# A change to a kernel

A Trainium2 kernel in Tile. Each change is traced through the code before it is run; then its result is given, and at the end why.

## The inputs

From the reference program:

~~~python
D_MODEL = 1024
BATCH = 1
SEQ = 512
DEPTH = 1
CHUNK = 64
EPS = 1e-6
D_A = D_MODEL
CONV_A = 3
D_B = D_MODEL
LRU_HEADS = 16
LRU_BW = D_B // LRU_HEADS
CONV_B = 4
LRU_C = 8.0
D_C = D_MODEL
RWKV_HEAD = 64
RWKV_HEADS = D_C // RWKV_HEAD
R_W = 64
R_A = 64
R_V = 32
R_G = 128
LNX_EPS = RWKV_HEAD * 1e-5
D_FF = 4 * D_MODEL
N_BRANCH = 3
COLS_A = 3 * D_A
COLS_B = 2 * D_B
COLS_GATE = N_BRANCH * D_MODEL
COLS_C = 3 * D_C + R_W + R_A + R_G
N_IN = COLS_A + COLS_B + COLS_GATE + COLS_C
DEPTH_2 = 2
GRID_W = 64
Q_BLOCK = 128
ROPE_THETA = 10000.0
MLA_HEADS = 8
MLA_Q_LORA = 512
MLA_KV_LORA = 256
MLA_NOPE = 64
MLA_ROPE = 32
MLA_V = 64
GQA_Q_HEADS = 8
GQA_KV_HEADS = 2
GQA_HEAD_DIM = 64
DIFF_HEADS = 8
DIFF_QK = 64
DIFF_V = 2 * DIFF_QK
REL_BUCKETS = 32
REL_MAX_DIST = 128
MOE_GROUPS = 4
MOE_EXPERTS_PER_GROUP = 8
MOE_EXPERTS = MOE_GROUPS * MOE_EXPERTS_PER_GROUP
MOE_TOP_K = 2
MOE_HIDDEN = 512
MOE_BLOCK = 128
AB_IN = sum(AB_SPLITS)
C_OUT = DIFF_HEADS * DIFF_V
def setup_inputs(seed=0):
    out = dict(first_inputs(seed))
    for name, value in second_inputs(seed + 1).items():
        if name != "x":
            out[name + "_2"] = value
    return out
def setup_inputs(seed=0):
    import zlib
    import numpy as np
    out = dict(_drawn_inputs(seed))
    spreads = {}
    factors = {'merge_b': 8.0,
     'lru_conv_b': 5.93,
     'lru_ba': 8.0,
     'lru_bi': 8.0,
     'rwkv_w2': 8.0,
     'rwkv_a0': 3.889,
     'rwkv_a2': 3.914,
     'rwkv_kk': 3.74,
     'rwkv_ka': 3.554,
     'rwkv_lnx_g': 3.142,
     'rwkv_lnx_b': 8.0,
     'norm_mix_2': 8.0,
     'norm_ffn_2': 4.076,
     'ab_q_a_norm_2': 8.0,
     'ab_w_qb_2': 3.135,
     'ab_kv_a_norm_2': 8.0,
     'ab_mla_qn_2': 8.0,
     'ab_mla_kn_2': 8.0,
     'ab_gqa_qn_2': 8.0,
     'ab_gqa_kn_2': 8.0,
     'c_qn_2': 8.0,
     'c_kn_2': 8.0,
     'c_lam_q1_2': 6.641,
     'c_lam_k1_2': 3.791,
     'c_lam_q2_2': 5.016,
     'c_lam_k2_2': 200.0,
     'c_subln_2': 8.0,
     'moe_b_group_2': 5.707,
     'moe_b_expert_2': 7.805}
    for name, (base, spread) in spreads.items():
        noise = np.random.default_rng([zlib.crc32(name.encode()), seed]).standard_normal(out[name].shape)
        drawn = base * np.exp(spread * noise) if base else spread * noise
        out[name] = __import__('jax').numpy.asarray(drawn.astype(out[name].dtype))
    for name, factor in factors.items():
        out[name] = (out[name] * factor).astype(out[name].dtype)
    return out
~~~

## The kernel

This version passes the check below. Parts that the changes do not touch are left out, as marked.

~~~python
import math
from contextlib import ExitStack
import numpy as np
import concourse.bass as bass
import concourse.tile as tile
from concourse import mybir
F32 = mybir.dt.float32
F32R = mybir.dt.float32r
I32 = mybir.dt.int32
AF = mybir.ActivationFunctionType
ALU = mybir.AluOpType
AX = mybir.AxisListType
PSUM = bass.MemoryType.PSUM
DRAM = bass.MemoryType.DRAM
P = 128
T = 512
D = 1024
NJ = D // P
# ... lines 19 to 37 left out
def lay_out_first(i):
# ... lines 39 to 45 left out
    for t in range(4):
        vec[f"cb{t}"] = g("lru_conv_w")[0, t]
# ... lines 48 to 87 left out
class Ctx:
    pass
def split3(nc, hi, lo, full, eng_lo=None):
    nc.scalar.activation(hi, full, AF.Copy)
    (eng_lo or nc.vector).tensor_tensor(lo, full, hi.bitcast(F32), op=ALU.subtract)
# ... lines 93 to 111 left out
def weights(nc, K):
    while len(K.got) < 2 and K.plan:
        src, gate = K.plan.pop(0)
# ... lines 115 to 123 left out
        split3(nc, wh, wl, raw)
        K.got.append((wh, wl))
    return K.got.pop(0)
# ... lines 127 to 133 left out
def channels(nc, K, ps, xn, gain, shift=None, tmp=None):
    for k in range(NJ):
        pt = to_channels(nc, K, ps, xn, k)
        if shift is None:
            nc.scalar.activation(K.hh[:, k], pt, AF.Copy, scale=gain(k))
            nc.vector.scalar_tensor_tensor(K.hl[:, k], pt, gain(k), K.hh[:, k].bitcast(F32), op0=ALU.mult, op1=ALU.subtract)
        else:
# ... lines 141 to 143 left out
            nc.gpsimd.tensor_scalar(K.hl[:, k], t, 1.0, shift(k), op0=ALU.mult, op1=ALU.add)
        yield
def need(K, k):
    while K.chunks is not None and K.n_chunks <= k + AHEAD:
        if next(K.chunks, 0) == 0:
# ... lines 149 to 152 left out
def first_block(tc, K, d, stage=9, dbg=None):
# ... lines 154 to 168 left out
    hh, hl = K.hh, K.hl
# ... lines 170 to 178 left out
    V = lambda n, j: pv[:, VI[n] * NJ + j: VI[n] * NJ + j + 1]
# ... lines 180 to 242 left out
    def dense(idx, name):
        assert order.pop(0) == idx
# ... lines 245 to 247 left out
        for k in range(NJ):
            need(K, k)
            mm3(nc, o, wh[:, k], wl[:, k], hh[:, k], hl[:, k], k == 0, k == NJ - 1)
# ... lines 251 to 254 left out
    def step():
        for e in list(sides):
            e[1] -= 1
            if e[1] <= 0:
                n = next(e[0], -1)
# ... lines 260 to 275 left out
    for out, h, g in ((xz, slice(0, 64), slice(64, P)), (xa, slice(64, P), slice(0, 64))):
# ... lines 277 to 284 left out
    split3(nc, xgh, xgl, xg)
# ... lines 286 to 293 left out
    def wpart(src, name):
# ... lines 295 to 298 left out
        split3(nc, h, lo, t)
        return h, lo
    def low_rank(o, src, name, x, h):
        wh, wl = wpart(src, name)
        nc.tensor.matmul(o, wh, x, start=True, stop=False)
        nc.tensor.matmul(o, wl[h], x[h], start=False, stop=True, tile_position=(h.start, 0))
# ... lines 305 to 319 left out
    def rkv(j, st):
# ... lines 321 to 328 left out
        low_rank(z, d["w2"][:, j * P:(j + 1) * P], "w2", xz, slice(0, 64))
# ... lines 330 to 332 left out
        low_rank(az, d["a2"][:, j * P:(j + 1) * P], "a2", xa, slice(64, P))
# ... lines 334 to 362 left out
        def rest():
# ... lines 364 to 375 left out
            yield 4
# ... lines 377 to 382 left out
            for hb in range(2):
                if hb:
                    yield
                pm = psx.tile([P, 8, 2 * L], F32, tag="x", name="pm")
                for c8 in range(8):
                    if c8 == 4:
                        yield
                    c = hb * 8 + c8
                    for h in range(2):
                        q = slice(64 * h, 64 * h + 64)
                        nc.tensor.matmul(pm[q, c8], bk[q, c].rearrange("p a l -> p (a l)"),
                                         ar[q, :, c], start=True, stop=True,
                                         tile_position=(64 * h, 64 * h))
                nc.vector.tensor_tensor(MT[:, hb * 8:hb * 8 + 8], pm, mask.unsqueeze(1).to_broadcast([P, 8, 2 * L]), op=ALU.mult)
            for h in range(2):
                q = slice(64 * h, 64 * h + L)
                nc.sync.dma_start(st["ad"][jj, h].rearrange("c s t -> s c t"), MT[q, :, 0:L])
            yield
            for hb in range(2):
                if hb:
                    yield
                pb = psx.tile([P, 8, 64], F32, tag="x", name="pb")
                for c8 in range(8):
                    if c8 == 4:
                        yield
                    c = hb * 8 + c8
                    for h in range(2):
                        q = slice(64 * h, 64 * h + 64)
                        nc.tensor.matmul(pb[q, c8], bk[q, c].rearrange("p a l -> p (a l)"), ident[q, q], start=True, stop=True,
                                         tile_position=(64 * h, 64 * h))
                nc.scalar.activation(BK[:, hb * 8:hb * 8 + 8], pb, AF.Copy)
            yield
            for hb in range(2):
                if hb:
                    yield
                pb = psx.tile([P, 8, 64], F32, tag="x", name="pvt")
                for c8 in range(8):
                    if c8 == 4:
                        yield
                    c = hb * 8 + c8
                    for h in range(2):
                        q = slice(64 * h, 64 * h + 64)
                        o = slice(64 * h + 32, 64 * h + 64)
                        nc.tensor.matmul(pb[o, c8], vs[q, c * L:(c + 1) * L], cen[q, q], start=True, stop=True,
                                         tile_position=(64 * h, 64 * h + 32))
                for h in range(2):
                    o = slice(64 * h + 32, 64 * h + 64)
                    nc.scalar.activation(st["vz"][o, hb * 8:hb * 8 + 8, jj], pb[o], AF.Copy)
            yield
# ... lines 432 to 436 left out
            yield
            MV = rk.tile([P, 2, 4, 64], F32, tag="MV", name="MV", bufs=2)
            pb = [psx.tile([P, 4, 64], F32, tag="x", name="pmv") for _ in range(2)]
            for g in range(4):
                if g == 2:
                    yield
                for c4 in range(4):
                    c = 4 * g + c4
                    for h in range(2):
                        o2 = slice(64 * h + 32, 64 * h + 64)
                        nc.tensor.matmul(pb[h][32 * c4:32 * c4 + 32, g], MT[o2, c, 0:L], st["vz"][o2, c, jj], start=True, stop=True,
                                         tile_position=(64 * h + 32, 32 * c4))
# ... lines 449 to 456 left out
        def then():
            yield from rest()
            if jj == NB - 1:
                side(batch(j // NB))
        side(then())
# ... lines 462 to 464 left out
        at = tp.tile([2 * n, L, L], F32, tag="at", name="at", bufs=1)
# ... lines 466 to 488 left out
    def apply_solved(st):
        for jj in range(NB):
            if jj:
                yield
            TT, AM, MV, MT = (st[n][jj] for n in ("TT", "AM", "MV", "MT"))
            for c4 in range(4):
                if c4:
                    yield
                r = slice(32 * c4, 32 * c4 + 32)
                pt = psx.tile([P, 4, 96], F32, tag="x", name="pta")
                for g in range(4):
                    for h in range(2):
                        q, o = slice(64 * h, 64 * h + 64), slice(64 * h, 64 * h + 32)
                        nc.tensor.matmul(pt[q, g, 0:L], AM[r, g, q], TT[r, h, g], start=True, stop=True, tile_position=(32 * c4, 64 * h))
                        nc.tensor.matmul(pt[o, g, L:], TT[r, h, g], MV[r, h, g], start=True, stop=True, tile_position=(32 * c4, 64 * h))
                nc.vector.tensor_copy(MT[:, c4:NCH:4, 0:L], pt[:, :, 0:L])
                for h in range(2):
                    o = slice(64 * h, 64 * h + 32)
                    nc.scalar.activation(st["vz"][o, c4:NCH:4, jj], pt[o, :, L:], AF.Copy)
    def chain(st):
        Vz = st["vz"]
        u0 = None
        ys = [psx.tile([P, T], F32, tag="y", name="y") for _ in range(NB)]
        heads = [(jj, h, slice(64 * h, 64 * h + 64)) for jj in range(NB) for h in range(2)]
        for c in range(NCH):
            uv = Vz[:, c]
            if c:
                for jj, h, q in heads:
                    nc.tensor.matmul(psr[64 * h:64 * h + 32, 0, jj], st["MT"][jj][q, c, 0:L], u0[q, jj], start=True, stop=True,
                                     tile_position=(64 * h, 64 * h))
                uv = tp.tile([P, NB, 64], F32, tag="uv", name="uv")
                nc.vector.tensor_tensor(uv, psr[:, 0], Vz[:, c], op=ALU.add)
            if c < NCH - 1:
                for jj, h, q in heads:
                    nc.tensor.matmul(psr[q, 1, jj], st["BK"][jj][q, c], uv[q, jj], start=True, stop=True,
                                     tile_position=(64 * h, 64 * h))
# ... lines 525 to 531 left out
            for jj, h, q in heads:
                oo = ys[jj][q, c * L:(c + 1) * L]
                if c:
                    nc.tensor.matmul(oo, u0[q, jj], st["ar"][jj][q, 1, c], start=True, stop=False, tile_position=(64 * h, 64 * h))
                nc.tensor.matmul(oo, uv[q, jj], st["MT"][jj][q, c, L:], start=c == 0, stop=True, tile_position=(64 * h, 64 * h))
# ... lines 537 to 539 left out
    def rwkv_out(j, st, y):
# ... lines 541 to 544 left out
        yield 2
        rb = head_sums(sq, blk2m, 64 * 1e-5, ALU.add)
        yield 4
# ... lines 548 to 554 left out
        yield
        while j not in m_d:
            yield
        m_ = reload_m(j)
        while j not in gc:
            yield
        nc.vector.scalar_tensor_tensor(ysb, gc.pop(j), 1.0, ysb, op0=ALU.add, op1=ALU.mult)
        nc.gpsimd.tensor_tensor(m_, m_, ysb, op=ALU.add)
        m_t[j] = m_
        if j < NJ - 2:
            nc.sync.dma_start(dm[j], m_)
    dm = K.dram.tile([NJ, P, T], F32, name="dm")
    def reload_m(j):
        m_ = wtile("m")
        nc.sync.dma_start(m_, dm[j])
        return m_
# ... lines 571 to 574 left out
    def lru(j, u, r_):
# ... lines 576 to 588 left out
        for _ in range(3):
# ... lines 590 to 598 left out
        yield
    def abg(j):
# ... lines 601 to 620 left out
        for t in range(3):
            nc.vector.scalar_tensor_tensor(u, xb[:, t:t + T], V(f"cb{t}", j), u, op0=ALU.mult, op1=ALU.add)
# ... lines 623 to 634 left out
        m_ = wtile("m")
        nc.vector.scalar_tensor_tensor(m_, t, 1.0, ya, op0=ALU.add, op1=ALU.mult)
        if dbg and "qa" in dbg:
            nc.sync.dma_start(dbg["qa"][j], m_)
# ... lines 639 to 642 left out
        nc.gpsimd.tensor_tensor(m_, m_, hb, op=ALU.add)
        nc.sync.dma_start(dm[j], m_)
# ... lines 645 to 651 left out
    def batch(b):
        st = sts[b]
        solve(st)
        yield 32
        yield from apply_solved(st)
        yield
        ys = chain(st)
        yield 30
        for j in range(NB):
            side(rwkv_out(NB * b + j, st, ys[j]))
            yield 4
# ... lines 663 to 673 left out
    while sides:
        step()
    for j, (tag, shape, bufs) in enumerate([("AM", [P, 4, P], 2)] * 2 + [("MV", [P, 2, 4, 64], 2)] * 2 + [("wc", [P, NCH, L + 1], 1), ("wi", [P, NCH, L + 1], 1)]):
# ... lines 677 to 682 left out
    for j in range(NJ):
        nc.scalar.activation(hh[:, j], m_t[j], AF.Copy, scale=0.5)
        nc.vector.scalar_tensor_tensor(hl[:, j], m_t[j], 0.5, hh[:, j].bitcast(F32), op0=ALU.mult, op1=ALU.subtract)
# ... lines 686 to 706 left out
    def tick():
# ... lines 708 to 710 left out
        for _ in range(1 + n_tick[0] % 2):
            next(side, None)
# ... lines 713 to 715 left out
    def rows_product(w, n, lhs, first_row=0, accs=(psa, psa), done=None):
        for half in range(2):
            acc = [accs[half].tile([P, T], F32, tag="acc" if accs[half] is psa else "mm", name="acc") for _ in range(4)]
            for i in range(n // 2):
                wh, wl = weights(nc, K)
                tick()
                for b in range(4):
                    t = slice(b * P, (b + 1) * P)
                    for q in range(2):
                        ah, al = lhs(2 * i + q)
                        c = slice(q * T, (q + 1) * T)
# ... lines 727 to 750 left out
    rows_product(d["w_out"], NJ, lambda k: (hh[:, k], hl[:, k]), accs=(ps, psa), done=scaled)
# ... lines 752 to 754 left out
    def up(g):
        gh = gp.tile([P, G, T], F32R, tag="gh", name="gh")
        gl = gp.tile([P, G, T], F32R, tag="gl", name="gl")
        for q in range(G):
# ... lines 759 to 761 left out
            for k in range(NJ):
                need(K, k)
                c = slice(k * P, (k + 1) * P)
                mm3(nc, o, wh[:, c], wl[:, c], hh[:, k], hl[:, k], k == 0, k == NJ - 1)
# ... lines 766 to 768 left out
            split3(nc, gh[:, q], gl[:, q], r)
        return gh, gl
    s1, s2 = sums(K, "x"), sums(K, "z")
    def final(b, half):
        c = slice(half * T, (half + 1) * T)
# ... lines 774 to 788 left out
    for g in range(4):
        nxt = up(g + 1) if g < 3 else None
        if g == 3:
            for _ in side:
                pass
# ... lines 794 to 797 left out
    if "ada_w" in d:
        for _ in mod_channels(nc, K, ps, xn, 0, 0, xnp):
            pass
# ... lines 801 to 818 left out
def lay_out_second(i):
# ... lines 820 to 828 left out
    mq, mk, gq, gk = (g(f"ab_{n}")[0] for n in ("mla_qn", "mla_kn", "gqa_qn", "gqa_kn"))
# ... lines 830 to 832 left out
    rot = np.concatenate([mq[64:], mk[64:]] + [np.concatenate([v[32 * a:32 * a + 32] for v in (gq, gq, gk)]) for a in range(2)])
# ... lines 834 to 846 left out
def ada(tc, K, d, tp, ps):
# ... lines 848 to 860 left out
    for l in range(2):
        mod = K.cg.tile([P, 6, NJ], F32, name=f"mod{l}")
        for q in range(6):
            acc = tp.tile([P, D], F32, tag="adac", name="adac", bufs=2)
            for k in range(NJ):
                yield
# ... lines 867 to 872 left out
            for h in range(2):
                if h:
                    yield
# ... lines 876 to 919 left out
def tok_product(nc, K, psa, n, kper, nk, lhs, done=None):
    acc = [psa.tile([P, T], F32, tag="acc", name="acc")[:, :n] for _ in range(4)]
    for i in range(nk // kper):
        wh, wl = weights(nc, K)
        for b in range(4):
            t = slice(b * P, (b + 1) * P)
            for q in range(kper):
                k = i * kper + q
                ah, al = lhs(k)
                c = slice(q * n, (q + 1) * n)
# ... lines 930 to 938 left out
def residual(nc, K, psa, x, lhs, ss, side):
    n_ = [0]
    for half in range(2):
        c = slice(half * T, (half + 1) * T)
# ... lines 943 to 949 left out
def scores(nc, S, qT, kT, rows, t):
    kw = dict(tile_position=(rows.start, 0)) if rows.stop - rows.start <= 64 else {}
# ... lines 952 to 954 left out
def pipeline(n, stages):
    last = max(lag for lag, _ in stages)
# ... lines 957 to 960 left out
def attention_ab(tc, K, d, dbg=None):
# ... lines 962 to 974 left out
    hlhs = lambda k: (K.hh[:, k], K.hl[:, k])
# ... lines 976 to 1084 left out
    def ahead(n):
# ... lines 1086 to 1097 left out
    def soft(n):
        u, b = n // 4, n % 4
        S = pss.tile([P, T], F32, tag="S", name="S")
        scores(nc, S, qTs[u], kTs[u], slice(64 * (u % 2), 64 * (u % 2) + 64) if u < 8 else slice(0, 96), slice(b * P, (b + 1) * P))
# ... lines 1102 to 1119 left out
    def values(n):
# ... lines 1121 to 1124 left out
        for k in range(4):
            for i in range(2):
                v = vg[:, k, j // 2] if j < 4 else va[:, k, 2 * (j - 4) + i]
                nc.tensor.matmul(o[64 * i:64 * i + 64], v, PTs[2 * j + i][:, k], start=k == 0, stop=k == 3, tile_position=(0, 64 * i))
        j = (j + 4) % 8
        nc.scalar.activation(K.hh[:, j], o, AF.Copy)
        nc.vector.tensor_tensor(K.hl[:, j], o, K.hh[:, j].bitcast(F32), op=ALU.subtract)
    pipeline(64, [(0, ahead), (0, soft), (0, side), (3, turn), (4, values)])
# ... lines 1133 to 1139 left out
def finish_mixer(tc, K, l, lhs):
    nc = tc.nc
    open_moe(tc, K, l)
    with tc.tile_pool(name=f"psao{l}", bufs=4, space=PSUM, reuse_waits="tile") as psa, \
            tc.tile_pool(name=f"pslo{l}", bufs=1, space=PSUM, reuse_waits="tile") as psl:
# ... lines 1145 to 1147 left out
NE = 32
CAP = 64
FIXED = 4
MORE = 27
BIG = 1.0e6
def moe_constants():
    tri = (np.arange(P)[:, None] < np.arange(P)[None, :]).astype(np.float32) - 1
    reset = np.tile((np.arange(4 * NE) % 4 != 0).astype(np.float32)[None], (P, 1))
# ... lines 1156 to 1158 left out
    e64 = np.tile(64 * np.arange(NE, dtype=np.float32)[None], (P, 1))
    return dict(mo_t=np.ascontiguousarray(np.concatenate([tri, im8, e64, reset], 1)), mo_c=np.ascontiguousarray(np.concatenate([iota, sp], 1)))
def lay_out_moe(i):
# ... lines 1162 to 1164 left out
    for l in range(2):
        w = np.concatenate([g("moe_w_group")[l], g("moe_w_expert")[l].transpose(1, 0, 2).reshape(D, NE)], 1)
        w = np.concatenate([w, np.zeros((D, 28), w.dtype)], 1)
        wr.append(w.reshape(NJ, P, 64).transpose(1, 0, 2))
        br.append(np.concatenate([g("moe_b_group")[l], g("moe_b_expert")[l].reshape(NE)]))
    return dict(mo_wr=np.ascontiguousarray(np.stack(wr)), mo_br=np.ascontiguousarray(np.stack(br)),
                moe_w_up=g("moe_w_up"), moe_w_down=g("moe_w_down"))
def open_moe(tc, K, l):
    nc, d = tc.nc, K.d
    K.es_moe, K.es_ew = ExitStack(), ExitStack()
    K.cm = cm = K.es_moe.enter_context(tc.tile_pool(name=f"cm{l}", bufs=1, reuse_waits="tile"))
    K.ew = K.es_ew.enter_context(tc.tile_pool(name=f"ew{l}", bufs=K.new, reuse_waits="tile"))
# ... lines 1177 to 1181 left out
def router(nc, K, l, ps):
    mc, wr, br = K.moe
    V, S_ = nc.vector, nc.scalar
# ... lines 1185 to 1187 left out
    pl = [ps.tile([P, 4, 36], F32, tag="pl", name="pl", bufs=2) for _ in range(3)]
    part = K.cm.tile([P, 4, 36], F32, name="part")
    K.logits = le, lg = K.cm.tile([P, 4, NE], F32, name="le"), K.cm.tile([P, 4, 4], F32, name="lg")
# ... lines 1191 to 1198 left out
        V.tensor_tensor(br, br, o, op=ALU.add)
        V.tensor_tensor(wr, wr, gain.unsqueeze(2).to_broadcast([P, NJ, 64]), op=ALU.mult)
# ... lines 1201 to 1208 left out
    def mult(half, b):
        o = pl[half + b // 3 if half else 0][:, b]
        if half:
            nc.tensor.matmul(o, K.ident, part[:, b], start=True, stop=False)
        for k in range(4):
            nc.tensor.matmul(o, turned[b][:, k], wr[:, 4 * half + k, 0:36], start=half == 0 and k == 0, stop=k == 3)
        if half == 0 and b == 3:
            V.tensor_copy(part, pl[0])
# ... lines 1217 to 1241 left out
def moe(tc, K, d, l, dbg=None):
# ... lines 1243 to 1246 left out
    cm, ew = K.cm, K.ew
# ... lines 1248 to 1251 left out
    px = pool(f"px{l}", 2, space=PSUM, side="left")
    pu = pool(f"pu{l}", 1, space=PSUM, side="left")
    pd = pool(f"pd{l}", 1, space=PSUM, side="left")
    gk = pool(f"gk{l}", 2)
    t1 = pool1(f"mt{l}")
    V, G_, S_ = nc.vector, nc.gpsimd, nc.scalar
    mc, wr, br = K.moe
    iota, sp = mc[:, :256], mc[:, 256:272]
    mt = t1.tile([P, P + 8 + 5 * NE], F32, name="mt")
    nc.sync.dma_start(mt, d["mo_t"])
    tri, im8, e64, reset = mt[:, :P], mt[:, P:P + 8], mt[:, P + 8:P + 8 + NE], mt[:, P + 8 + NE:]
    gain, shift, wg = K.router
    hhv = K.hh.rearrange("p k t -> p (k t)").rearrange("p (b f) -> p b f", f=D)
    hlv = K.hl.rearrange("p k t -> p (k t)").rearrange("p (b f) -> p b f", f=D)
# ... lines 1266 to 1271 left out
    for b in range(4):
        for h in range(2):
            c = slice(h * T, (h + 1) * T)
            if b < 2:
                G_.tensor_scalar(hhv[:, b, c], x[:, b, c], rr[b], 0.0, op0=ALU.mult, op1=ALU.add)
# ... lines 1277 to 1280 left out
            else:
                t = t1.tile([P, T], F32, tag="tab", name="lo")
                G_.tensor_scalar(t, x[:, b, c], rr[b], 0.0, op0=ALU.mult, op1=ALU.add)
                G_.tensor_tensor(hlv[:, b, c], t, hhv[:, b, c].bitcast(F32), op=ALU.subtract)
    n_ = [0]
    def tl(*sh, keep=False):
        n_[0] += 1
        return (cm if keep else t1).tile([P, *sh], F32, name=f"rt{n_[0]}")
    def bc(t, *sh):
        return t.to_broadcast([P, *sh])
    le, lg = K.logits
    le = le.rearrange("p b (g e) -> p (b g) e", e=8)
    def first_max(v, m, n):
        mx = tl(m)
        V.tensor_reduce(mx, v, axis=AX.X, op=ALU.max)
        q = tl(m, n)
        V.tensor_tensor(q, v, bc(mx.unsqueeze(2), m, n), op=ALU.is_equal)
        V.tensor_tensor(q, q, bc(im8[:, :n].unsqueeze(1), m, n), op=ALU.mult)
        mn = tl(m)
        V.tensor_reduce(mn, q, axis=AX.X, op=ALU.min)
        V.tensor_tensor(q, bc(im8[:, :n].unsqueeze(1), m, n), bc(mn.unsqueeze(2), m, n), op=ALU.is_equal)
        return mx, q
    m1, oh1 = first_max(le, 16, 8)
    V.scalar_tensor_tensor(le, oh1, -1e30, le, op0=ALU.mult, op1=ALU.add)
    gmx, ohg = first_max(lg, 4, 4)
    m2, oh2 = first_max(le, 16, 8)
    ohs = tl(16, 8)
    V.tensor_tensor(ohs, oh1, oh2, op=ALU.add)
    og = bc(ohg.unsqueeze(3), 4, 4, 8)
    As = tl(NE, 4)
    v4 = lambda t: t.rearrange("p (b g) e -> p b g e", g=4)
    V.tensor_tensor(As.rearrange("p (g e) b -> p b g e", e=8), v4(ohs), og, op=ALU.mult)
    inc_ = tl(NE, 4)
    V.tensor_tensor_scan(inc_.rearrange("p e b -> p (e b)"), reset, As.rearrange("p e b -> p (e b)"), 0.0, op0=ALU.mult, op1=ALU.add)
    pc = px.tile([P, 5, NE], F32, tag="c", name="pc")
    nc.tensor.matmul(pc[:, 0:4].rearrange("p a e -> p (a e)"), tri, As.rearrange("p e b -> p (e b)"), start=True, stop=False)
    nc.tensor.matmul(pc[:, 0:4].rearrange("p a e -> p (a e)"), K.ones, inc_.rearrange("p e b -> p (e b)"), start=False, stop=True)
    rank = pc[:, 0:4].rearrange("p a e -> p (a e)").rearrange("p (e b) -> p e b", b=4)
    A = tl(2, 4, NE)
    for i, oh in enumerate((oh1, oh2)):
        V.tensor_tensor(A[:, i].rearrange("p b (g e) -> p b g e", e=8), v4(oh), og, op=ALU.mult)
    far, sl_ = tl(NE, 4), tl(NE, 4)
    V.tensor_scalar(far, rank, float(CAP), BIG, op0=ALU.is_ge, op1=ALU.mult)
    V.tensor_tensor(sl_, rank, bc(e64.unsqueeze(2), NE, 4), op=ALU.add)
    V.tensor_tensor(far, far, sl_, op=ALU.add)
    prod = tl(2, 4, NE)
    slot, slot2 = tl(2, 4, keep=True), tl(2, 4, keep=True)
    by = lambda t: bc(t.rearrange("p e b -> p b e").unsqueeze(1), 2, 4, NE)
    V.tensor_tensor(prod, A, by(far), op=ALU.mult)
    V.tensor_reduce(slot, prod, axis=AX.X, op=ALU.add)
    def gather(g, xe):
        Gm = gk.tile([P, 4, 256], F32R, tag="Gm", name="Gm", bufs=1)
        sg = slot
        if g:
            sg = K.small.tile([P, 2, 4], F32, tag="sg", name="sg")
            V.tensor_scalar(sg, slot2, -256.0 * g, None, op0=ALU.add)
        for b in range(4):
# ... lines 1338 to 1343 stand in the diff
            for i in range(2):
                c = slice((2 * k2 + i) * P, (2 * k2 + i + 1) * P)
                for b in range(4):
                    nc.tensor.matmul(o[:, i], hhv[:, b, c], Gm[:, b], start=b == 0, stop=False)
                    nc.tensor.matmul(o[:, i], hlv[:, b, c], Gm[:, b], start=False, stop=b == 3)
            for i in range(2):
                modulate(S_ if i else V, t[:, i], o[:, i], 2 * k2 + i)
            xe.append(t)
            yield
    def load_e(src, e, i):
        t = ew.tile([P, 2, D], F32, tag="ew", name="ew")
        rows = slice(2 * i * P, (2 * i + 2) * P)
        if isinstance(e, int):
            nc.sync.dma_start(t, src[l, e, rows].rearrange("(k p) f -> p k f", p=P))
        else:
            nc.sync.dma_start(t, src[l, bass.ds(e, 1), rows].rearrange("o (k p) f -> p (o k) f", p=P))
        return t
    def pair_experts(q):
# ... lines 1362 to 1367 stand in the diff
        o = [pu.tile([P, T], F32, tag=f"u{h}", name=f"u{h}") for h in range(2)]
        for i in range(4):
            step(i)
            ws = [load_e(d["moe_w_up"], e, i) for e in es2]
# ... lines 1372 to 1377 stand in the diff
                        nc.tensor.matmul(o[h][s], xe[i][:, kk, c0 + 64 * z:c0 + 64 * z + 64], ws[z][:, kk, h * T:(h + 1) * T],
                                         start=k == 0, stop=k == NJ - 1, tile_position=(0, 64 * z))
        return o, held
    ge = tl(4, 4)
    V.tensor_tensor(ge, lg, bc(gmx.unsqueeze(2), 4, 4), op=ALU.subtract)
    S_.activation(ge, ge, AF.Exp)
    gs = tl(4)
    V.tensor_reduce(gs, ge, axis=AX.X, op=ALU.add)
    e2 = tl(4, 4)
    V.tensor_tensor(e2, m2.rearrange("p (b g) -> p b g", g=4), m1.rearrange("p (b g) -> p b g", g=4), op=ALU.subtract)
    V.tensor_tensor(e2, e2, ohg, op=ALU.mult)
    d2 = tl(4)
    V.tensor_reduce(d2, e2, axis=AX.X, op=ALU.add)
    S_.activation(d2, d2, AF.Exp)
    gate = tl(2, 4, keep=True)
    V.scalar_tensor_tensor(gs, d2, 1.0, gs, op0=ALU.add, op1=ALU.mult)
    V.reciprocal(gate[:, 0], gs)
    V.tensor_tensor(gate[:, 1], gate[:, 0], d2, op=ALU.mult)
    rows, grow = K.rows, gp.tile([P, 2, T], F32, name="grow")
    def turn(n, src, q, dst):
        o = px.tile([P, T], F32, tag="c", name="rowt")
        for b in range(4):
            nc.tensor.matmul(o[:, b * P:(b + 1) * P], src[:, q, b:b + 1].to_broadcast([P, P]), K.ident, start=True, stop=True)
        if n % 2:
            S_.activation(dst, o, AF.Copy)
        else:
            V.tensor_copy(dst, o)
    tabi = cm.tile([P, 16], I32, name="tabi")
    seat = cm.tile([P, NE], I32, name="seat")
    oslot = tl(2, 4, keep=True)
    def past():
        pn = px.tile([P, NE], F32, tag="c", name="pn")
        nc.tensor.matmul(pn, K.ones, inc_[:, :, 3], start=True, stop=True)
        cnt = tl(NE)
        V.tensor_copy(cnt, pn)
        top, es, mine, seats = tl(1), tl(1), tl(NE), tl(NE)
        V.scalar_tensor_tensor(mine, e64, float(CAP * FIXED), cnt, op0=ALU.is_ge, op1=ALU.mult)
        V.tensor_reduce(top, mine, axis=AX.X, op=ALU.max)
        V.scalar_tensor_tensor(mine, mine, top, e64, op0=ALU.is_equal, op1=ALU.mult)
        V.tensor_reduce(es, mine, axis=AX.X, op=ALU.max)
        V.tensor_scalar(mine, e64, es, None, op0=ALU.is_equal)
        V.tensor_scalar(top, es, -1.0, float(CAP * MORE), op0=ALU.mult, op1=ALU.add)
        V.tensor_scalar(seats, mine, top, None, op0=ALU.mult)
        V.tensor_tensor(seats[:, MORE:MORE + 1], seats[:, MORE:MORE + 1], top, op=ALU.subtract)
        V.tensor_tensor(prod, A, bc(seats.unsqueeze(1).unsqueeze(1), 2, 4, NE), op=ALU.mult)
        move = tl(2, 4)
        V.tensor_reduce(move, prod, axis=AX.X, op=ALU.add)
        V.tensor_tensor(slot2, slot, move, op=ALU.add)
        V.tensor_tensor(seats, seats, e64, op=ALU.add)
        V.tensor_scalar(seat, seats, 1.0 / CAP, None, op0=ALU.mult)
        nb = tl(NE)
        V.tensor_scalar(nb, cnt, float(CAP), None, op0=ALU.is_gt)
        for m in range(2, 8):
            V.scalar_tensor_tensor(nb, cnt, float(CAP * m), nb, op0=ALU.is_gt, op1=ALU.add)
        own, nbm = tl(1), tl(NE)
        V.tensor_tensor(nbm, nb, mine, op=ALU.mult)
        V.tensor_reduce(own, nbm, axis=AX.X, op=ALU.max)
        V.tensor_scalar(own, own, 1.0, None, op0=ALU.max)
        V.tensor_tensor(nb, nb, nbm, op=ALU.subtract)
        inc = tl(NE)
        V.tensor_tensor_scan(inc, nb, nb, 0.0, op0=ALU.add, op1=ALU.bypass)
        V.tensor_scalar(inc, inc, own, None, op0=ALU.add)
        exc = tl(NE)
        V.tensor_tensor(exc, inc, nb, op=ALU.subtract)
        V.tensor_scalar(mine, mine, -1.0, 1.0, op0=ALU.mult, op1=ALU.add)
        V.tensor_tensor(exc, exc, mine, op=ALU.mult)
        V.tensor_scalar(exc, exc, float(CAP), -float(CAP), op0=ALU.mult, op1=ALU.add)
        tab = t1.tile([P, T], F32, tag="tab", name="tab").rearrange("p (a e) -> p a e", e=NE)
        V.tensor_tensor(tab, bc(inc.unsqueeze(1), 16, NE), bc(iota[:, 0:16].unsqueeze(2), 16, NE), op=ALU.is_le)
        tabr = tl(16)
        V.tensor_reduce(tabr, tab, axis=AX.X, op=ALU.add)
        V.tensor_scalar(es, es, 1.0 / CAP, None, op0=ALU.mult)
        V.tensor_scalar(nbm[:, 0:16], iota[:, 0:16], own, es, op0=ALU.is_lt, op1=ALU.mult)
        V.tensor_tensor(tabr, tabr, nbm[:, 0:16], op=ALU.add)
        V.tensor_scalar(tabr, tabr, float(NE - 1), None, op0=ALU.min)
        V.tensor_copy(tabi[:, 0:15], tabr[:, 1:16])
        V.tensor_scalar(tabi[:, 15:16], inc[:, NE - 1:NE], -1.0, None, op0=ALU.add)
        V.tensor_tensor(sl_, rank, bc(exc.unsqueeze(2), NE, 4), op=ALU.add)
        V.tensor_scalar(far, rank, float(CAP), BIG, op0=ALU.is_lt, op1=ALU.mult)
        V.tensor_tensor(sl_, sl_, far, op=ALU.subtract)
        V.tensor_tensor(prod, A, by(sl_), op=ALU.mult)
        V.tensor_reduce(oslot, prod, axis=AX.X, op=ALU.add)
    g2b = K.grow
# ... lines 1461 to 1466 stand in the diff
            past()
            for q in range(2):
                turn(q, slot2, q, rows[:, q])
        if i == 2:
            for q in range(2):
                turn(q + 1, gate, q, grow[:, q])
    hidden = up(0, pair_experts(0), xe, step)
    es1.close()
    sp64 = K.cm.tile([P, 1], F32, name="sp64")
    V.tensor_copy(sp64[0:64], sp[0:64, 0:1])
    V.tensor_scalar(sp64[64:128], sp[64:128, 0:1], -64.0, None, op0=ALU.add)
    keep = dict(sp64=sp64, oslot=oslot, orow=rows, grow=grow, iota=iota, sp=sp, g2b=g2b, tabi=tabi, hhv=hhv, hlv=hlv, modulate=modulate)
    wk = pool(f"wk{l}", 2)
    def slots_of(places, GT, tmp, gs1):
        for i in range(2):
            V.scalar_tensor_tensor(tmp, rows[:, i], places, grow[:, i], op0=ALU.is_equal, op1=ALU.mult, accum_out=gs1[:, i:i + 1])
# ... lines 1483 to 1493 stand in the diff
        slots_of(sp[:, q:q + 1], GT, tmp, gs1)
# ... lines 1495 to 1500 stand in the diff
        S_.activation(aT, pt, AF.Copy)
        down = more(held) if more else None
        o = [pd.tile([P, T], F32, tag=f"d{h}", name=f"d{h}") for h in range(2)]
        for i in range(2):
            ws = [load_e(d["moe_w_down"], e, i) for e in es2]
            for kk in range(2):
                k = 2 * i + kk
                for h in range(2):
                    for z in range(2):
                        s = slice(64 * z, 64 * z + 64)
                        nc.tensor.matmul(o[h][s], aT[:, k, s], ws[z][:, kk, h * T:(h + 1) * T],
# ... lines 1512 to 1518 stand in the diff
        gs = K.small.tile([P, 2], F32, tag="gs1", name="gso")
        GT = m_["GT"] = gk.tile([P, T], F32R, tag="xe0", name="GTo", bufs=1)
        slots_of(sp64, GT, wk.tile([P, T], F32, tag="sl", name="tmo", bufs=1), gs)
        for q in range(2):
            turn(q, slot2, q, rows[:, q])
        u = [pu.tile([P, T], F32, tag=f"u{a}", name=f"uo{a}")[:, :256] for a in range(2)]
        for k in range(NJ):
            for a in range(2):
                for z in range(2):
                    nc.tensor.matmul(u[a][64 * z:64 * z + 64], xo[:, k], held[k // 2][:, k % 2, a * T + z * 256:a * T + z * 256 + 256],
                                     start=k == 0, stop=k == NJ - 1, tile_position=(0, 64 * z))
        sl = wk.tile([P, T], F32, tag="sl", name="slo", bufs=1)[:, :256]
        S_.activation(sl, u[0], AF.Silu)
        V.scalar_tensor_tensor(sl, u[1], gs[:, 0:1], sl, op0=ALU.mult, op1=ALU.mult)
        pt = px.tile([P, 4, P], F32, tag="x", name="aTo")[:, :2]
        for c in range(2):
            nc.tensor.transpose(pt[:, c], sl[:, c * P:(c + 1) * P], K.ident)
        aT = gk.tile([P, 2, P], F32, tag="Gm", name="aTo", bufs=1)
        S_.activation(aT, pt, AF.Copy)
        y = m_["y"] = pu.tile([P, T], F32, tag="u0", name="yo")
        def down(i, w):
            for kk in range(2):
                for z in range(2):
                    nc.tensor.matmul(y[64 * z:64 * z + 64], aT[:, kk, 64 * i:64 * i + 64], w[:, kk, z * T:(z + 1) * T],
                                     start=i == 0 and kk == 0, stop=i == 1 and kk == 1, tile_position=(0, 64 * z))
        return down
    m_ = {}
    def more_out():
        y = gk.tile([P, T], F32, tag="xe1", name="ys", bufs=1)
        yh = gk.tile([P, T], F32R, tag="xe2", name="yho", bufs=1)
        yl = gk.tile([P, T], F32R, tag="xe3", name="ylo", bufs=1)
        for h in range(2):
            q = slice(64 * h, 64 * h + 64)
# ... lines 1552 to 1589 stand in the diff
    K.es_ew.close()
    overflow(tc, K, d, l, keep | dict(xo=xo))
    es_g.close()
    if l == 0:
        open_wp(tc, K, 1)
    K.es_moe.close()
def gather_more(nc, K, og, iota, hhv, hlv, modulate, xo, new_gm, new_xr, new_ps):
    V, S_ = nc.vector, nc.scalar
    Gm = new_gm()
    for b in range(4):
        V.tensor_scalar(Gm[:, b], iota[:, :64], og[:, 0, b:b + 1], None, op0=ALU.is_equal)
    for b in range(4):
        V.scalar_tensor_tensor(Gm[:, b], iota[:, :64], og[:, 1, b:b + 1], Gm[:, b].bitcast(F32), op0=ALU.is_equal, op1=ALU.add)
    for h in range(2):
        o = new_ps()
        for b in range(4):
            for i, w in enumerate((hhv, hlv)):
                nc.tensor.matmul(o[:64], Gm[:, b], w[:, b, h * T:(h + 1) * T], start=b == 0 and i == 0, stop=b == 3 and i == 1)
        xr = new_xr()[:64]
        S_.activation(xr, o[:64], AF.Copy)
        o = new_ps().rearrange("p (c e) -> p c e", e=P)[:, :, :64]
        for c in range(4):
            nc.tensor.transpose(o[:, c], xr[:, c * P:(c + 1) * P], K.ident[:64, :64])
        for c in range(4):
            modulate(V if h else S_, xo[:, 4 * h + c], o[:, c], 4 * h + c)
def overflow(tc, K, d, l, k_):
    nc = tc.nc
    V, G_, S_ = nc.vector, nc.gpsimd, nc.scalar
    x = K.x
    oslot, orow, grow, iota, sp, g2b, tabi, hhv, hlv = (k_[n] for n in ("oslot", "orow", "grow", "iota", "sp", "g2b", "tabi", "hhv", "hlv"))
    xe = k_["xo"]
    modulate = k_["modulate"]
    es = ExitStack()
    pool = lambda name, bufs=1, **k: es.enter_context(tc.tile_pool(name=name, bufs=bufs, reuse_waits="tile", **k))
    off = k_["sp64"]
    cm = pool(f"oc{l}", side="right")
    sp64 = cm.tile([P, 2], F32, name="sp64")
    V.tensor_copy(sp64[:, 0:1], off)
    V.memset(sp64[:, 1:2], 0.0)
    def block(it):
        with tc.tile_pool(name=f"ow{l}", bufs=6, reuse_waits="tile") as ow, \
                tc.tile_pool(name=f"ok{l}", bufs=1, reuse_waits="tile") as wk, \
                tc.tile_pool(name=f"op{l}", bufs=2, space=PSUM, reuse_waits="tile") as ps, \
                tc.tile_pool(name=f"oq{l}", bufs=1, space=PSUM, reuse_waits="tile") as pq:
            e = nc.values_load(tabi[0:1, 0:15][0:1, bass.ds(it, 1)], engines=(mybir.EngineType.SP,), min_val=0, max_val=NE - 1)
            def load_e(src, i):
                t = ow.tile([P, 2, D], F32, tag="ow", name="ow")
                nc.sync.dma_start(t, src[l, bass.ds(e, 1), 2 * i * P:(2 * i + 2) * P].rearrange("o (k p) f -> p (o k) f", p=P))
                return t
            V.tensor_scalar(sp64[:, 1:2], sp64[:, 1:2], float(CAP), None, op0=ALU.add)
            sg = wk.tile([P, 2, 4], F32, name="sg")
            V.tensor_scalar(sg, oslot, sp64[:, 1:2], None, op0=ALU.subtract)
            gather_more(nc, K, sg, iota, hhv, hlv, modulate, xe, lambda: wk.tile([P, 4, 64], F32R, name="Gm"),
                        lambda: wk.tile([P, T], F32, tag="xr", name="xr", bufs=2), lambda: pq.tile([P, T], F32, tag="y", name="xg"))
            spq = wk.tile([P, 1], F32, name="spq")
            V.tensor_tensor(spq, sp64[:, 0:1], sp64[:, 1:2], op=ALU.add)
            gs = wk.tile([P, 2], F32, name="gs")
            GT = wk.tile([P, T], F32R, name="GT")
            tm = wk.tile([P, T], F32, name="tm")
# ... lines 1649 to 1652 left out
            V.scalar_tensor_tensor(GT, orow[:, 1], spq, tm, op0=ALU.is_equal, op1=ALU.add)
            u = [pq.tile([P, T], F32, tag=f"u{a}", name=f"u{a}")[:, :256] for a in range(2)]
            for i in range(4):
                w = load_e(d["moe_w_up"], i)
                for kk in range(2):
                    k = 2 * i + kk
                    for a in range(2):
                        for z in range(2):
                            nc.tensor.matmul(u[a][64 * z:64 * z + 64], xe[:, k], w[:, kk, a * T + z * 256:a * T + z * 256 + 256],
                                             start=k == 0, stop=k == NJ - 1, tile_position=(0, 64 * z))
            sl = wk.tile([P, 256], F32, name="sl")
            S_.activation(sl, u[0], AF.Silu)
            V.scalar_tensor_tensor(sl, u[1], gs[:, 0:1], sl, op0=ALU.mult, op1=ALU.mult)
            pt = ps.tile([P, 2, P], F32, tag="x", name="aT")
            for c in range(2):
                nc.tensor.transpose(pt[:, c], sl[:, c * P:(c + 1) * P], K.ident)
            aT = wk.tile([P, 2, P], F32, name="aT")
            S_.activation(aT, pt, AF.Copy)
            y = pq.tile([P, T], F32, tag="y", name="y")
            for i in range(2):
                w = load_e(d["moe_w_down"], i)
                for kk in range(2):
                    for z in range(2):
                        nc.tensor.matmul(y[64 * z:64 * z + 64], aT[:, kk, 64 * i:64 * i + 64], w[:, kk, z * T:(z + 1) * T],
                                         start=i == 0 and kk == 0, stop=i == 1 and kk == 1, tile_position=(0, 64 * z))
            ys = wk.tile([P, T], F32, name="ys")
            yh = wk.tile([P, T], F32R, name="yh")
            yl = wk.tile([P, T], F32R, name="yl")
            for h in range(2):
                q = slice(64 * h, 64 * h + 64)
                V.tensor_tensor(ys[q], y[q], g2b[q, h * T:(h + 1) * T], op=ALU.mult)
            split3(nc, yh, yl, ys)
            for b in range(4):
                for h in range(2):
                    q = slice(64 * h, 64 * h + 64)
                    o = ps.tile([P, T], F32, tag="c", name="cb", bufs=3)
                    t = GT[q, b * P:(b + 1) * P]
                    nc.tensor.matmul(o, t, yh[q], start=True, stop=False, tile_position=(64 * h, 0))
                    nc.tensor.matmul(o, t, yl[q], start=False, stop=True, tile_position=(64 * h, 0))
                    c = slice(h * T, (h + 1) * T)
# ... lines 1693 to 1720 left out
def bias_rows(tc, K, d, wtile, ps):
# ... lines 1722 to 1726 left out
    for h in range(2):
        c = slice(h * T, (h + 1) * T)
# ... lines 1729 to 1731 left out
        nc.tensor.matmul(o[:8], rb[:32, :8], oh[:32], start=True, stop=True, tile_position=(0, 0))
# ... lines 1733 to 1735 left out
def c_constants(nc, K, d, tp):
    V, S_ = nc.vector, nc.scalar
# ... lines 1738 to 1752 left out
def mixer_c(tc, K, d, dbg=None):
    nc = tc.nc
    V, G_, S_ = nc.vector, nc.gpsimd, nc.scalar
# ... lines 1756 to 1769 left out
    hlhs = lambda k: (K.hh[:, k], K.hl[:, k])
    with tc.tile_pool(name="cxn", bufs=1, reuse_waits="tile") as xp:
# ... lines 1772 to 1777 left out
        for _ in mod_channels(nc, K, ps, xn, l, 0, xp):
            pass
# ... lines 1780 to 1791 left out
        V.scalar_tensor_tensor(lo, pt, g, h.bitcast(F32), op0=ALU.mult, op1=ALU.subtract)
        return h, lo
    st = {}
    def prepare(h, ps):
        gi = h // 4
        e = slice(h % 4 * 128, h % 4 * 128 + 128)
# ... lines 1798 to 1807 left out
    for gi in range(2):
        for wi, nm in ((0 + gi, "q"), (2 + gi, "k"), (4 + gi, "v")):
# ... lines 1810 to 1826 left out
            while len(later) > (0 if nm == "v" else 4):
                tv, rr = later.pop(0)
                G_.tensor_tensor(tv, tv, rr.unsqueeze(2).to_broadcast([P, 8, 64]), op=ALU.mult)
# ... lines 1830 to 1837 left out
    def ahead(n):
        if n % 4 == 2 and n // 4 < 7:
            prepare(n // 4 + 1, pst)
    def soft(n):
        c, b = st[n // 4], n % 4
        t = slice(b * P, (b + 1) * P)
        pr = []
        sm = K.small.tile([P, 2], F32, tag="sm", name="sm", bufs=4)
        for s in range(2):
            S = pss.tile([P, T], F32, tag="S", name="S")
            scores(nc, S, c.qT, c.kT, slice(64 * s, 64 * s + 64), t)
# ... lines 1849 to 1851 left out
            G_.tensor_scalar(mx, mx, -1.0, 0.0, op0=ALU.mult, op1=ALU.add)
# ... lines 1853 to 1858 left out
        V.scalar_tensor_tensor(c.A[b], pr[1], rho, pr[0], op0=ALU.mult, op1=ALU.add)
# ... lines 1860 to 1867 left out
    def values(n):
# ... lines 1869 to 1877 left out
        c.on = tp.tile([P, 4, P], F32, tag="on", name="on")
# ... lines 1879 to 1884 left out
        G_.tensor_tensor(c.on, c.on, rr.unsqueeze(2).to_broadcast([P, 4, P]), op=ALU.mult)
    def finish(n):
# ... lines 1887 to 1893 left out
        V.scalar_tensor_tensor(K.hl[:, h], pt, sub, K.hh[:, h].bitcast(F32), op0=ALU.mult, op1=ALU.subtract)
    pipeline(32, [(0, ahead), (0, soft), (1, turn), (2, values), (5, finish)])
# ... lines 1896 to 1905 left out
def program(tc, d, out):
    nc = tc.nc
    with ExitStack() as es:
# ... lines 1909 to 1922 left out
        K.hl = hp.tile([P, NJ, T], F32R, name="hl")
# ... lines 1924 to 1945 left out
~~~

## The check

Each version is built for the chip and then run in the instruction-level simulator with its race detector on. The run must end, and the outputs must be finite and agree with the reference within bounds. A version can fail by a data race, a semaphore race, a deadlock, NaN or inf, wrong values, a read of memory that it has not written, or a refusal by the build. The simulator fills memory that was never written with NaN and refuses most reads of bytes that still belong to an earlier tile. Tile gives a tile its slot at its first write; tiles of one tag take their slots in the order in which the code first writes them, while other ready work may be reordered; a deadlock over slots is found when the kernel is built.

## Change 1, to the kernel above

~~~diff
--- before.py
+++ after.py
@@ -1338,6 +1338,7 @@
             V.tensor_scalar(Gm[:, b], iota, sg[:, 0, b:b + 1], None, op0=ALU.is_equal)
         for b in range(4):
             V.scalar_tensor_tensor(Gm[:, b], iota, sg[:, 1, b:b + 1], Gm[:, b].bitcast(F32), op0=ALU.is_equal, op1=ALU.add)
+        yield
         for k2 in range(4):
             t = gk.tile([P, 2, 256], F32, tag=f"xe{k2}", name="xe", bufs=1)
             o = px.tile([P, 2, 256], F32, tag="x", name="xg")
@@ -1362,6 +1363,7 @@
         if 2 * q < FIXED:
             return 2 * q, 2 * q + 1
         return [nc.values_load(seat[0:1, e:e + 1], engines=(mybir.EngineType.SP,), min_val=0, max_val=NE - 1) for e in (2 * q, 2 * q + 1)]
+    late = []
     def up(q, es2, xe, step=lambda i: None):
         held = []
         c0 = (q % 2) * P
@@ -1372,6 +1374,8 @@
             held.append(ws[1])
             for kk in range(2):
                 k = 2 * i + kk
+                if 1 < k < 7 and late:
+                    late.pop(0)()
                 for h in range(2):
                     for z in range(2):
                         s = slice(64 * z, 64 * z + 64)
@@ -1461,6 +1465,7 @@
     gate_rows(nc, K, g2b, l, 1)
     xe = []
     rows0 = gather(0, xe)
+    next(rows0)
     def step(i):
         next(rows0)
         if i == 1:
@@ -1483,11 +1488,10 @@
         V.tensor_tensor(gs1[:, 0:1], gs1[:, 0:1], gs1[:, 1:2], op=ALU.add)
         V.tensor_scalar(tmp, rows[:, 0], places, None, op0=ALU.is_equal)
         V.scalar_tensor_tensor(GT, rows[:, 1], places, tmp, op0=ALU.is_equal, op1=ALU.add)
-    def pair(q, xe, more=None):
+    def pair(q, xe, between, more=None):
         es2 = pair_experts(q)
         gs1 = K.small.tile([P, 2], F32, tag="gs1", name="gs1")
-        GT = wk.tile([P, T], F32R, tag="GT", name="GT", bufs=1)
-        yh = wk.tile([P, 2, T], F32R, tag="yh", name="yh", bufs=1)
+        GT = wk.tile([P, T], F32R, tag="GT", name="GT")
         aT = wk.tile([P, 4, P], F32, tag="aT", name="aT", bufs=1)
         sl = wk.tile([P, T], F32, tag="sl", name="sl", bufs=1)
         tmp = wk.tile([P, T], F32, tag="sl", name="tmp", bufs=1)
@@ -1495,6 +1499,10 @@
         o, held = up(q, es2, xe) if q else hidden
         S_.activation(sl, o[0], AF.Silu)
         V.scalar_tensor_tensor(sl, o[1], gs1[:, 0:1], sl, op0=ALU.mult, op1=ALU.mult)
+        while late:
+            late.pop(0)()
+        for _ in between:
+            pass
         pt = px.tile([P, 4, P], F32, tag="x", name="aT")
         for k in range(4):
             nc.tensor.transpose(pt[:, k], sl[:, k * P:(k + 1) * P], K.ident)
@@ -1512,7 +1520,7 @@
                                          start=k == 0, stop=k == 3, tile_position=(0, 64 * z))
             if down:
                 down(i, ws[1])
-        return GT, yh, o
+        return GT, o
     def more(held):
         for q in range(2):
             turn(q, oslot, q, rows[:, q])
@@ -1552,38 +1560,48 @@
             V.tensor_tensor(y[q], m_["y"][q], g2b[q, h * T:(h + 1) * T], op=ALU.mult)
         split3(nc, yh, yl, y)
         return yh, yl
-    def combine(GT, yh, o, also=None):
-        for h in range(2):
+    def combine(GT, o, also=None):
+        yhl, extra = [], []
+        def part(h, b):
             c = slice(h * T, (h + 1) * T)
-            y = wk.tile([P, T], F32, tag="sl", name="y", bufs=1)
-            yl = wk.tile([P, T], F32R, tag="yl", name="yl", bufs=1)
-            V.tensor_tensor(y, o[h], g2b[:, c], op=ALU.mult)
-            split3(nc, yh[:, h], yl, y, eng_lo=None if also else G_)
-            if also and h == 0:
-                also = also()
-            for b in range(4):
-                t = GT[:, b * P:(b + 1) * P]
-                ob = px.tile([P, T], F32, tag="c", name="cb")
-                nc.tensor.matmul(ob, t, yh[:, h], start=True, stop=False)
-                nc.tensor.matmul(ob, t, yl, start=False, stop=not also)
-                if also:
-                    q = slice(64 * h, 64 * h + 64)
-                    t = m_["GT"][q, b * P:(b + 1) * P]
-                    for i in range(2):
-                        nc.tensor.matmul(ob, t, also[i][q], start=False, stop=i == 1, tile_position=(64 * h, 0))
-                V.tensor_tensor(x[:, b, c], x[:, b, c], ob, op=ALU.add)
+            if b == 0:
+                y = wk.tile([P, T], F32, tag="sl", name="y", bufs=1)
+                yhl[:] = (wk.tile([P, T], F32R, tag="y" + n, name="y" + n, bufs=1) for n in "hl")
+                V.tensor_tensor(y, o[h], g2b[:, c], op=ALU.mult)
+                split3(nc, *yhl, y, eng_lo=G_)
+                if also and h == 0:
+                    extra[:] = also()
+            t = GT[:, b * P:(b + 1) * P]
+            ob = px.tile([P, T], F32, tag="c", name="cb")
+            nc.tensor.matmul(ob, t, yhl[0], start=True, stop=False)
+            nc.tensor.matmul(ob, t, yhl[1], start=False, stop=not extra)
+            if extra:
+                q = slice(64 * h, 64 * h + 64)
+                t = m_["GT"][q, b * P:(b + 1) * P]
+                for i in range(2):
+                    nc.tensor.matmul(ob, t, extra[i][q], start=False, stop=i == 1, tile_position=(64 * h, 0))
+            V.tensor_tensor(x[:, b, c], x[:, b, c], ob, op=ALU.add)
+        late.extend(lambda h=h, b=b: part(h, b) for h in range(2) for b in range(4))
     xo = wg
-    for g in range(8):
-        if g:
-            xe = []
-            for _ in gather(g, xe):
-                pass
-        if g == MORE // 4:
+    for q in range(NE // 2):
+        ahead, then = [], xe
+        if q % 2 and q < NE // 2 - 1:
+            then = []
+            ahead = gather(q // 2 + 1, then)
+            next(ahead)
+        here = q == MORE // 2
+        if q == MORE // 2 - 1:
             gather_more(nc, K, oslot, iota, hhv, hlv, modulate, xo, lambda: gk.tile([P, 4, 256], F32R, tag="Gm", name="Gmo", bufs=1)[:, :, :64],
                         lambda: wk.tile([P, T], F32, tag="sl", name="xro", bufs=1), lambda: px.tile([P, T], F32, tag="x", name="xgo"))
-        for i in range(2):
-            here = 2 * g + i == MORE // 2
-            combine(*pair(2 * g + i, xe, more if here else None), more_out if here else None)
+        combine(*pair(q, xe, [] if here else ahead, more if here else None), more_out if here else None)
+        if here:
+            while late:
+                late.pop(0)()
+        for _ in ahead:
+            pass
+        xe = then
+    while late:
+        late.pop(0)()
     for q in range(2):
         turn(q, oslot, q, rows[:, q])
     es.close()
~~~

### Trace

1. The hunks, in order.
 - `gather`: a bare `yield` after the `Gm` build (tag `Gm`, `bufs=1`, pool `gk`; also `sg`).
 - `late = []`, a list of closures, before `up`.
 - `up`: for k = 2..6 one closure is popped and run ahead of the expert matmuls.
 - `next(rows0)` after `rows0 = gather(0, xe)`.
 - `pair`: new argument `between`; `GT` goes from `bufs=1` to the pool's 2; `yh` `[P, 2, T]` goes; `late` is drained and `between` exhausted after `sl` and before the transposes; it returns `GT, o`.
 - `combine`: becomes eight deferred `part(h, b)`; tags `sl`, `yh`, `yl` in `wk`, `c` in `px`; `also` runs in `part(0, 0)`; `eng_lo=G_` always.
 - Main loop: over q = 0..15; odd q below 15 starts `gather(q // 2 + 1, then)`; `gather_more` at q = 12; `here` at q = 13.

2. Generator counts. `gather` now yields 1 + 4 times. `next(rows0)` takes the first, and `step(0..3)` in `up(0, ...)` takes the four k2 yields. Each k2 appends its `xe` before yielding, and `step(i)` precedes the use of `xe[i]`. The body of `up(0)` sees `late` empty. In the loop, `next(ahead)` takes the first yield and the `for` takes the other four. Closed by those counts.

3. Space. `GT` was 1 × 512 × 4 = 2048 B and is now 4096 B. `yh` was 2 × 512 × 4 = 4096 B and is now 2048 B. `yl` stays 2048 B. The net change is zero.

4. First trips, q = 0 and 1. `pair(0, ...)` uses `hidden`; `combine` queues 8 closures holding `o` (tags `d0`, `d1`, `bufs` 1) and `GT`. At q = 1 `next(ahead)` writes `Gm` of group 1. Is the `Gm` of group 0 still needed? All its matmuls were written in `up(0)`, so it is released. `pair(1)` writes a second `GT`, which `bufs` 2 permits while the first is still read.

5. Tag `sl` (one slot) in `pair(1)`. First writes in code order: `tmp` in `slots_of`; `y` of part (0,0) at k = 2; parts (0,1), (0,2), (0,3) at k = 3, 4, 5; `y` of part (1,0) at k = 6; then `sl` by `S_.activation(sl, o[0], AF.Silu)`. Could a leftover part write `y` while `sl` still waits for its transposes? Five parts are popped in `up`; the three left are (1,1), (1,2), (1,3), and only `b == 0` allocates `y`. None touches `sl`. Closed by `if b == 0:`.

6. Do the deferred reads of `o` outlive their slots? `while late: late.pop(0)()` stands before the new `o = [pd.tile(...)]` of the same pair. All eight reads of the old `d0`, `d1` precede the new first write. `yh`, `yl` of h = 1 are first written at k = 6, after the four parts of h = 0 have read theirs. Closed. `split3` with `G_` subtracts SBUF `y` and `hi` into SBUF `yl`; no PSUM operand reaches GpSimd, which the Trainium skill's PSUM page forbids.

7. Tags `xe0`..`xe3` (one slot each) at q = 1. The rest of `gather(1)` runs in `for _ in between`, after `up(1)` has read all of the old `xe`. The slots can be released, and the transposes' `px` tile `x` comes after the gather's own. Closed for the ordinary odd pairs 1, 3, ..., 11.

8. q = 12. `gather_more` writes `Gmo` in tag `Gm`. Group 6's `Gm` was consumed in `pair(11)`'s `between`. Its `xro` in tag `sl` follows `pair(11)`'s finished `sl`. The eight parts of q = 11 are still queued, but their `y` is first written later than `xro`. No cycle here.

9. q = 13. `MORE // 2` = 27 // 2 = 13, so `here` is true. The guard `if q % 2 and q < NE // 2 - 1` is 13 odd and 13 < 15, also true. So `ahead = gather(7, then)` and `next(ahead)` writes all of `Gm` for group 7 into the single `Gm` slot. The call is `pair(q, xe, [] if here else ahead, more ...)`, so `between` is empty and the matmuls that read that `Gm` are not written inside this pair. They are written in `for _ in ahead: pass`, after `combine` and after the drain under `if here`.

10. What does `more(held)` need meanwhile? It allocates `aT = gk.tile([P, 2, P], F32, tag="Gm", name="aTo", bufs=1)` and writes it by `S_.activation(aT, pt, AF.Copy)`. That is the same pool and tag with one slot. Group 7's `Gm` took the slot first. `aTo` must therefore wait for the release of `Gm`, which depends on every accessor of it, including the matmuls of `gather(7)` for k2 = 0..3.

11. Can those matmuls run ahead of `aTo`, since other ready work may be reordered? Each k2 writes a `px` tile of tag `x`, and `modulate` moves it into `t`, tag `xe{k2}`, `bufs=1`. For k2 = 0 the slot `xe0` is asked for by `GT = m_["GT"] = gk.tile([P, T], F32R, tag="xe0", name="GTo", bufs=1)`, first written in `more` before gather 7's `t`. Tiles of one tag are first written in code order, so `t` waits for `GTo` to be released.

12. What releases `GTo`? Its readers are the parts of q = 13: `t = m_["GT"][q, b * P:(b + 1) * P]` as an operand with `extra[i][q]`. `extra` comes from `more_out`, whose `yho`, `ylo` come from `m_["y"]`, the `y` that `down(i, w)` forms from `aT`, that is `aTo`.

13. The cycle is then: `aTo` waits for `Gm` of group 7; `Gm` waits for the matmuls of k2 = 2 and 3 at least; those need a `px` tile of tag `x`, of which the pool has 2; the tiles of k2 = 0 and 1 are released only once `modulate` has written `xe0` and `xe1`; `xe0` waits for `GTo`; `GTo` waits for products of `aTo`. Tag `xe1` closes the same way through `ys`, written by `more_out` from `y`. Is there a spare slot anywhere? `Gm`, `xe0` and `xe1` all state `bufs=1`, and `px` was opened with 2 buffers. The old loop ran group 7's gather only after both pairs of group 6, so `aTo` found the slot empty.

14. Remaining places. `rows` is turned to `oslot` and back in `more`; `GT` of pair 13 was built before, so its deferred parts keep the right slots. The drain under `here` empties `late` before `up(14)` reuses `u0`, which `yo` holds. For q = 15 no gather starts, and the final `while late` drains before the later `turn` calls. None of these fails on its own.

15. Weighing. The arithmetic, the `sl` order and the `d0`/`d1` lifetimes hold. The one fault is the `Gm` slot at q = 13, where a tile started early is kept across a second user of its single slot. It does not depend on timing, since the cycle holds for every permitted order, and slot deadlocks are found at the build. The forecast is a deadlock, with `aTo` waiting on group 7's `Gm`.

Verdict before the run: it deadlocks (chance of passing: 3 in 100).

### Result

The version deadlocked.

~~~text
DeadlockException: Deadlock detected!
Tile aTo_17182 (needed by I-17183, InstActivation from kernel.py::1545) is waiting for a slot of tag 'Gm' of pool 'gk0' (bufs=1); all of that tag's slots are held by Gm_16967.
Tile cb_17244 (needed by I-17245, InstMatmult from kernel.py::1576) is waiting for a slot of tag 'c' of pool 'px0' (bufs=2); all of that tag's slots are held by cb_17232, cb_17238.
Tile tmp_17390 (needed by I-17391, InstTensorScalarPtr from kernel.py::1487) is waiting for a slot of tag 'sl' of pool 'wk0' (bufs=1); all of that tag's slots are held by y_17256.
Tile yh_17257 (needed by I-17260, InstActivation from kernel.py::91) is waiting for a slot of tag 'yh' (without tag= or offset=, a tile's tag is its name) of pool 'wk0' (bufs=1); all of that tag's slots are held by yh_17220.
Tile xg_17307 (needed by I-17308, InstMatmult from kernel.py::1348) is waiting for a slot of tag 'x' of pool 'px0' (bufs=2); all of that tag's slots are held by aTo_17179, xg_17287.
Tile xe_17286 (needed by I-17304, InstTensorScalarPtr from kernel.py::1270) is waiting for a slot of tag 'xe0' of pool 'gk0' (bufs=1); all of that tag's slots are held by GTo_17123.
Tile ew_17512 (needed by I-17513, InstDMACopy from kernel.py::1360) is waiting for a slot of tag 'ew' (without tag= or offset=, a tile's tag is its name) of pool 'ew0' (bufs=14); all of that tag's slots are held by ew_17189, ew_17205, ew_17398, ew_17400, ew_17410, ew_17412, ew_17422, ew_17424, ew_17434, ew_17436, ew_17456, ew_17458, ew_17468, ew_17470.
If the tiles on a line above must be live at the same time, raise bufs= for their tag or give some of them another tag.
  line 1960, in kernel: with tile.TileContext(nc) as tc:
~~~

## Trying a fix

Steps 9 to 13 found this. `aTo_17182` waits for `Gm_16967`, group 7's early tile; `xe_17286` waits for `GTo_17123`. One detail differs: tag `x` is held by `aTo_17179` and `xg_17287`. At q = 13 the early `next(ahead)` must come after `more` and its parts.

~~~diff
--- before.py
+++ after.py
@@ -1589,5 +1589,6 @@
             then = []
             ahead = gather(q // 2 + 1, then)
-            next(ahead)
+            if q != MORE // 2:
+                next(ahead)
         here = q == MORE // 2
         if q == MORE // 2 - 1:
~~~

At q = 13 the generator now starts in `for _ in ahead`, which takes all five yields after the drain. `aTo` then finds `Gm` free, and `GTo`, `ys`, `yho` and `ylo` have all their readers before group 7 asks for `xe0` to `xe3`. The other odd pairs keep the early build, and no pool grows. The remaining risk is a second fault at pairs 14 and 15 or in left-out lines, which looks small. Chance of passing: 90 in 100.

The patched version passed the check.

The run confirms that starting group 7's gather after the drain removes the deadlock; the patched version was not run on a chip. The patch cures the fault and gives up only the early `Gm` build beside pair 13. The cause's "must come after `more` and its parts" is too strong: a free slot of another tag for the SBUF `aTo` would also break the cycle and keep the early build, which this run did not test.

## Why change 1 failed

The rule, from the task text, the message and step 10, is that a tag with `bufs=1` goes to its tiles in the order of first writes, each after the last accessor of the one before. The kernel before the change started group 7's gather only after pair 13, so `more` had finished with the slot before the next `Gm` asked for it.

On a chip. The build stops while the instructions are being ordered, so no program exists and nothing reaches a chip.

The trace in hindsight. Steps 9 to 13 decided it.

Step 13 is partly false where it gives both `x` slots to "the tiles of k2 = 0 and 1", as the try notes; its "the matmuls of k2 = 2 and 3 at least" is true but short by one. The k2 = 1 tile already waits for a slot, so the matmuls of three of the four k2 are blocked. The `xe1` edge through `ys` is not in the message and is not needed.

Other counts recompute: five parts at k = 2..6, a space change of zero, 27 // 2 = 13. One does not: in step 6, "All eight reads of the old `d0`, `d1`" is false, since only the two parts with `b == 0` read `o[h]`. The order that step 6 concludes still holds, and the pass of the patched version leaves the checks of steps 5 and 6 standing. No second fault showed.

To carry over. When a generator is started early so that it fills a single-slot tile and is finished later, list every other first write to that tag between the two points, including special-case branches such as the one pair that runs `more`. Count too which PSUM slots its remaining matmuls would need.
